# A change to a kernel

A Trainium2 kernel in raw Bass. Each change is traced through the code before it is run; then its result is given, and at the end why.

## The inputs

From the reference program:

~~~python
D_MODEL = 1024
BATCH = 1
SEQ = 256
DEPTH = 2
PLE_DIM = 256
N_EVEN = (DEPTH + 1) // 2
N_ODD = DEPTH // 2
DA_HEADS = 4
DA_HEAD_DIM = 64
DA_V_DIM = 2 * DA_HEAD_DIM
DA_QK_WIDTH = DA_HEADS * 2 * DA_HEAD_DIM
DA_WIDTH = DA_HEADS * DA_V_DIM
ROPE_THETA = 500000.0
ROT_DIM = DA_HEAD_DIM // 4
Q_BLOCK = 128
SC_WIDTH = 512
SC_WIDTH_CONV = 3
EVEN_IN_WIDTH = 3 * DA_QK_WIDTH // 2 * 2 // 2 * 0 + DA_QK_WIDTH * 2 + DA_WIDTH + 3 * SC_WIDTH
GM_WIDTH = D_MODEL
GM_GROUPS = 8
GM_GROUP_CH = GM_WIDTH // GM_GROUPS
GM_CHUNK = 128
D_FF = 2816
N_EXPERTS = 8
TOP_K = 2
MOE_BLOCK = 256
RMS_EPS = 1e-6
LN_EPS = 1e-5
HEAD_DIM = 64
D_MIX = D_MODEL
N_MIXERS = 4
N_GROUP_HEADS = D_MIX // (N_MIXERS * HEAD_DIM)
QB = 128
NEG = -1e30
TINY = 1e-30
BIG = 1e9
SWA_HEADS = N_GROUP_HEADS
SWA_KV_HEADS = 2
SWA_WINDOW = 128
MLA_HEADS = N_GROUP_HEADS
MLA_Q_RANK = 3 * D_MODEL // 16
MLA_KV_RANK = D_MODEL // 8
MLA_NOPE = 64
MLA_ROPE = 32
MLA_V = 64
ROPE_THETA_2 = 10000.0
NSA_CMP_LEN = 32
def setup_inputs(seed=0):
    out = dict(first_inputs(seed))
    for name, value in second_inputs(seed + 1).items():
        if name != "x":
            out[name + "_2"] = value
    return out
def setup_inputs(seed=0):
    import zlib
    import numpy as np
    out = dict(_drawn_inputs(seed))
    spreads = {}
    factors = {'ln_ple': 3.44,
     'c_ln_b': 4.944,
     'norm_mix_g_2': 8.0,
     'norm_mlp_g_2': 4.542,
     'b_ada_2': 2.674,
     'swa_sinks_2': 28.112,
     'mla_q_norm_g_2': 8.0,
     'mla_kv_norm_g_2': 8.0,
     'nsa_cmp_pos_k_2': 8.0,
     'nsa_cmp_pos_v_2': 31.15,
     'nsa_cmp_k_w1_2': 4.334,
     'nsa_cmp_k_w2_2': 4.198,
     'final_norm_g_2': 8.293}
    for name, (base, spread) in spreads.items():
        noise = np.random.default_rng([zlib.crc32(name.encode()), seed]).standard_normal(out[name].shape)
        drawn = base * np.exp(spread * noise) if base else spread * noise
        out[name] = jnp.asarray(drawn.astype(out[name].dtype))
    for name, factor in factors.items():
        out[name] = (out[name] * factor).astype(out[name].dtype)
    return out
~~~

## The kernel

This version passes the check below. Parts that the changes do not touch are left out, as marked.

~~~python
import math
from contextlib import ExitStack
import numpy as np
import concourse.bass as bass
from concourse import mybir
F32 = mybir.dt.float32
I32 = mybir.dt.int32
U32 = mybir.dt.uint32
ALU = mybir.AluOpType
ACT = mybir.ActivationFunctionType
AX = mybir.AxisListType
P = 128
D = 1024
S = 256
KT = D // P
QB = S // P
BANK = 512
SLOT = 2048
RING = 11
F1 = 2816
NE = 8
J1 = F1 // 256
F2 = 4 * D
J2 = F2 // 256
# ... lines 25 to 39 left out
W_FFN0 = W_OUT0 + 4
W_PLE0 = W_FFN0 + 3 * J1
W_CIN = W_PLE0 + 5
W_COUT = W_CIN + 8
W_MOE = W_COUT + 4
W_PLE1 = W_MOE + 3 * J1 * NE
W_BLK = W_PLE1 + 5
B_ADAC, B_ADAR, B_IN, B_V, B_CMP, B_SMALL, B_OUT, B_MLP = 0, 16, 24, 33, 35, 37, 38, 42
B_ALL = B_MLP + 2 * J2
SLOTS = W_BLK + 2 * B_ALL
COLS = {}
# ... lines 51 to 57 stand in the diff
NCOLS = _at
DBG = None
NORMS = ["mix0", "ffn0", "ple0", "mix1", "ffn1", "ple1", "b0mix", "b0mlp", "b1mix", "b1mlp"]
def attention_groups(block_layer):
    if block_layer is None:
# ... lines 63 to 66 left out
GROUP_BASE = [0, 4, 16]
def swiglu_up(j):
    return 3 * j if j else 1
def mlp_up(j):
    return 2 * j - 1 if j else 0
def build(nc, a, out):
    stream, consts, pos, lam_in, ln_rows, w_s, sinks, bada_rows, fin_row, x_in = (
        a[n] for n in ("stream", "consts", "pos", "lam", "ln_rows", "w_s", "sinks", "bada_rows", "fin_row", "x"))
    with ExitStack() as ctx:
        def sb(name, shape, dt=F32):
            return ctx.enter_context(nc.sbuf_tensor(name, shape, dt))
        def sem(name):
            return ctx.enter_context(nc.semaphore(name))
        ps = ctx.enter_context(nc.psum_tensor("ps", [P, 8, BANK], F32))
        ring = sb("ring", [P, RING, SLOT])
        resid = sb("resid", [P, QB, D])
        xT = sb("xT", [P, KT, S])
        rows = sb("rows", [P, QB, D])
        catT = sb("catT", [P, KT, S])
        arena = sb("arena", [P, 8192])
        score = sb("score", [P, 2, 4, S + 1])
        probT = sb("probT", [P, 2, 8, P])
        grow = sb("grow", [P, 2, D])
# ... lines 90 to 96 stand in the diff
        csilu = sb("csilu", [P, KT])
        ada = sb("ada", [P, 32])
        modg = sb("modg", [P, 2, 8])
        lam = sb("lam", [P, 8])
        lamv = sb("lamv", [P, 4 * 64])
        sink = sb("sink", [P, 2, 4])
        sub8 = sb("sub8", [P, 1])
        bn = sb("bn", [P, 2, 2, 6])
        mv = sb("mv", [P, 2, 2])
        posi = sb("posi", [P, S], I32)
        gates = sb("gates", [P, QB, 16])
        top = sb("top", [P, QB, 8])
# ... lines 109 to 114 stand in the diff
        def col(name, a=0, n=None):
            lo, hi = COLS[name]
            return con[:, lo + a:(lo + a + n if n is not None else hi)]
        ident = col("ident")
        zqk = arena[:, 0:2048].rearrange("p (t s) -> p t s", s=S)
        zbch = arena[:, 2048:5120].rearrange("p (t s) -> p t s", s=S)
        v1 = arena[:, 5120:6144].rearrange("p (b n) -> p b n", b=QB)
        cos0, sin0 = arena[:, 6144:6400], arena[:, 6400:6656]
        ang, turns = arena[:, 6656:6912], arena[:, 6912:7168]
        u_rows = arena[:, 0:2048].rearrange("p (b n) -> p b n", b=QB)
# ... lines 125 to 132 stand in the diff
        km = arena[:, 6656:7680].rearrange("p (h s) -> p h s", h=4)
        vm = arena[:, 7680:8192].rearrange("p (b n) -> p b n", b=QB)
        flat0 = score[:, 0].rearrange("p a b -> p (a b)")
        flat1 = score[:, 1].rearrange("p a b -> p (a b)")
        blk = flat1[:, 0:2 * 16 * NCMP].rearrange("p (v l n) -> p v l n", v=2, n=NCMP)
        acth = catT[:, 0:4].rearrange("p (q a) s -> p q (a s)", q=2)
        hidT = catT[:, 4:8].rearrange("p (q a) s -> p q (a s)", q=2)
        def bank(b, n=1):
            return ps[:, b:b + n, :].rearrange("p b n -> p (b n)")
        landed = [sem(f"landed{r}") for r in range(RING)]
        slot_done = sem("slot_done")
# ... lines 144 to 148 left out
        consts_made = sem("consts_made")
# ... lines 150 to 173 left out
        resid_ready = sem("resid_ready")
        act_ready = sem("act_ready")
        hid_ready = sem("hid_ready")
# ... lines 177 to 179 left out
        ws_masked = sem("ws_masked")
        spatial_ready = sem("spatial_ready")
        spatial_gated = sem("spatial_gated")
# ... lines 183 to 193 stand in the diff
        squares_ready = sem("squares_ready")
        latsum_ready = sem("latsum_ready")
        latms_ready = sem("latms_ready")
# ... lines 197 to 207 left out
        sink_ready = sem("sink_ready")
        dve_step = sem("dve_step")
        act_step = sem("act_step")
# ... lines 211 to 216 stand in the diff
            return ap.unsqueeze(1).broadcast_to([ap.shape[0], n, ap.shape[1]])
        block = ctx.enter_context(nc.Block())
        @block.sync
        def _(sp):
# ... lines 221 to 231 stand in the diff
            sp.wait_ge(resid_ready, 12)
            sp.dma_start(out.rearrange("(b p) n -> p b n", p=P), rows[:, :, :]).then_inc(out_done, 16)
            sp.wait_ge(out_done, 16)
        @block.tensor
        def _(pe):
            def slot(n):
                pe.wait_ge(landed[n % RING], 16 * (n // RING + 1))
                return ring[:, n % RING, :]
# ... lines 240 to 249 left out
            def tiles(n0, count, job0, fresh):
                for s in range(count):
# ... lines 252 to 258 left out
                    last.then_inc(slot_done, 1)
            def row_product(n0, src, b0):
                for s in range(4):
# ... lines 262 to 269 left out
                    last.then_inc(slot_done, 1)
            def value_rows(n0):
                for s in range(2):
# ... lines 273 to 278 left out
                    last.then_inc(slot_done, 1)
# ... lines 280 to 287 left out
            def attention(layer):
                groups = attention_groups(layer)
                base = GROUP_BASE[0 if layer is None else layer + 1]
# ... lines 291 to 367 left out
            def up(slots, j, ready):
                if j >= 2:
                    pe.wait_ge(hid_ready, ready(j - 2))
                for get, b in slots:
                    w = get()
                    for i in range(2):
                        for k in range(KT):
                            last = pe.matmul(ps[:, b, i * S:(i + 1) * S], w[:, k, i * P:(i + 1) * P],
                                             xT[:, k, :], start=k == 0, stop=k == KT - 1)
                    last.then_inc(slot_done, 1)
            def down(get, j, ready, first, final):
                pe.wait_ge(hid_ready, ready(j))
                w = get()
                for kk in range(2):
                    for t in range(QB):
                        for half in range(2):
# ... lines 384 to 410 stand in the diff
            rowsT(0)
            tiles(W_QK, 4, 0, True)
            tiles(W_BCH, 6, 4, False)
            value_rows(W_V)
            pe.wait_ge(projT_kept, 10)
            for t in range(8):
                last = pe.matmul(ps[:, t // 2, (t % 2) * S:(t % 2 + 1) * S], col("rot0"), zqk[:, t, :],
# ... lines 418 to 422 left out
            pe.wait_ge(heads_ready, 1)
            cat_transpose(4)
            pe.wait_ge(catT_kept, 2)
# ... lines 426 to 432 stand in the diff
                for k in range(2):
                    for t in range(QB):
                        for half in range(2):
                            a = (2 * layer + k) * S + t * P
                            last = pe.matmul(ps[:, 2 * t + half, :], col("ple", a, P),
                                             w[:, k, half * BANK:(half + 1) * BANK], start=k == 0, stop=k == 1)
                last.then_inc(slot_done, 1)
# ... lines 440 to 442 left out
            row_product(W_CIN, xT, 0)
            row_product(W_CIN + 4, xT, 4)
# ... lines 445 to 457 left out
            rowsT(4)
            for t in range(QB):
                for k in range(KT):
# ... lines 461 to 484 stand in the diff
                n0 = W_BLK + l * B_ALL
                pe.wait_ge(csilu_ready, 2)
                pe.wait_ge(resid_ready, 7 + 2 * l)
                for s in range(16):
                    w = slot(n0 + B_ADAC + s).rearrange("p (k n) -> p k n", k=KT)
                    for i in range(2):
                        for k in range(KT):
                            last = pe.matmul(ps[:, 0, 2 * s + i:2 * s + i + 1], w[:, k, i * P:(i + 1) * P],
                                             csilu[:, k:k + 1], start=k == 0, stop=k == KT - 1)
                    last.then_inc(slot_done, 1)
                for s in range(8):
                    w = slot(n0 + B_ADAR + s).rearrange("p (k n) -> p k n", k=2)
                    for kk in range(2):
                        for half in range(2):
                            k = 2 * (s % 4) + kk
# ... lines 500 to 502 left out
                    last.then_inc(slot_done, 1)
# ... lines 504 to 520 left out
                for which in range(2):
# ... lines 522 to 525 left out
                    last.then_inc(slot_done, 1)
# ... lines 527 to 544 left out
                pe.matmul(ps[0:NCMP, 7, 64:128], hidc[:, 1, 0:NCMP], cv2, start=True, stop=True)\
                    .then_inc(slot_done, 1)
                pe.wait_ge(mlaheads_kept, l + 1)
                pe.wait_ge(gates_ready, l + 1)
                for h in range(4):
                    pe.matmul(ps[:, 2 + h // 2, (h % 2) * S:(h % 2 + 1) * S], col("rotm"), qm[:, h, :],
                              start=True, stop=True)
                last = pe.matmul(ps[:, 1, 0:S], col("rotm"), zT[:, T_KPE, :], start=True, stop=True)
                last.then_inc(mlarot_ready, 1)
                pe.wait_ge(mla_ready, l + 1)
                pe.wait_ge(cmp_kept, l + 1)
                attention(l)
                pe.wait_ge(mixed_kept, GROUP_BASE[1 + l] + 12)
                cat_transpose(8)
# ... lines 559 to 575 stand in the diff
            steps = [0]
            def link(ins):
                steps[0] += 1
                ins.then_inc(dve_step, 1)
                dve.wait_ge(dve_step, steps[0])
            roots = [0]
            def root(src, n, scale, eps):
                dve.tensor_scalar(stat[:, 0:n], src, scale, eps, ALU.mult, ALU.add).then_inc(root_asked, 1)
                roots[0] += 1
                dve.wait_ge(root_ready, roots[0])
            def norm_rows():
                for t in range(QB):
                    link(dve.tensor_tensor_reduce(out=rows[:, t, :], in0=resid[:, t, :], in1=resid[:, t, :],
                                                  scale=1.0, scalar=0.0, op0=ALU.mult, op1=ALU.add,
# ... lines 590 to 607 left out
            def gain(k):
                return col("gain", 8 * k, 8)
            def add_branch(gate=None):
                for t in range(QB):
                    for half in range(2):
                        c = slice(half * BANK, (half + 1) * BANK)
                        src = ps[:, 4 + 2 * t + half, :]
                        if gate is not None:
                            link(dve.tensor_tensor(rows[:, t, c], src, gate[:, c], ALU.mult))
                            src = rows[:, t, c]
                        ins = dve.tensor_tensor(resid[:, t, c], resid[:, t, c], src, ALU.add)
                        if (t, half) == (1, 1):
                            ins.then_inc(resid_ready, 1)
                        else:
                            link(ins)
            def attention(layer):
                groups = attention_groups(layer)
                base = GROUP_BASE[0 if layer is None else layer + 1]
                def soften(i):
# ... lines 627 to 637 left out
                    else:
                        table = {"swa": col("window", qb * S, kw), "nsac": col("nsac", qb * NCMP, NCMP)}
                        first = {"swa": 0, "moba": 2}.get(kind, 1)
# ... lines 641 to 652 left out
                    dve.tensor_tensor(sc, sc, bc(m, sc.shape[2]), ALU.subtract).then_inc(shifted, 1)
                def finish(i):
# ... lines 655 to 676 left out
                    if kind.startswith("nsa"):
# ... lines 678 to 682 left out
                        if kind == "nsac":
                            link_kept(dve.tensor_tensor(dst, src, bc(coef, 64), ALU.mult), g)
                        else:
                            tmp = catT[:, 0, :].rearrange("p (u n) -> p u n", u=4)
                            link_kept(dve.tensor_tensor(tmp, src, bc(coef, 64), ALU.mult), g)
                            link(dve.tensor_tensor(dst, dst, tmp, ALU.add))
                    else:
                        dve.wait_ge(mixed_ready, g + 1)
                        link_kept(dve.tensor_tensor(dst, src, bc(rden, 64), ALU.mult), g)
                soften(0)
                for i in range(len(groups)):
                    if i + 1 < len(groups):
                        soften(i + 1)
                    finish(i)
# ... lines 697 to 716 stand in the diff
            magic = 1.5 * 2.0 ** 23
            link(dve.tensor_scalar(turns, ang, 1.0 / (2 * math.pi), magic, ALU.mult, ALU.add))
            link(dve.tensor_scalar(turns, turns, -magic, None, ALU.add))
# ... lines 720 to 722 left out
            for c in (c1, c2, c3):
                link(dve.scalar_tensor_tensor(out=ang, in0=turns, scalar=-c, in1=ang, op0=ALU.mult, op1=ALU.add))
# ... lines 725 to 728 left out
            dve.tensor_scalar(turns, turns, -1.0, math.pi / 2, ALU.mult, ALU.add).then_inc(angles_ready, 1)
            for i in range(2):
                link(dve.tensor_tensor_reduce(out=rows[:, 0, 0:64], in0=lamv[:, 128 * i:128 * i + 64],
# ... lines 732 to 741 left out
            dve.tensor_copy(c_all[:, :, :], bc(csilu[:, :], P)).then_inc(csilu_ready, 1)
# ... lines 743 to 749 left out
            dve.tensor_tensor(zqk, zqk, rtmp, ALU.add).then_inc(roped, 1)
# ... lines 751 to 775 left out
            dve.wait_ge(slot_done, W_OUT0 + 4)
            add_branch()
            dve.wait_ge(resid_ready, 1)
# ... lines 779 to 781 left out
            dve.wait_ge(slot_done, W_FFN0 + 3 * J1)
            add_branch()
            dve.wait_ge(resid_ready, 2)
            def ple(layer, n):
                for t in range(QB):
                    for half in range(2):
# ... lines 788 to 791 left out
                        if (t, half) == (1, 1):
                            ins.then_inc(resid_ready, 1)
                            dve.wait_ge(resid_ready, n)
# ... lines 795 to 808 left out
            for t in range(QB):
# ... lines 810 to 812 left out
                dve.tensor_tensor(v_rows[:, t, :], v_rows[:, t, :], ln_b, ALU.add).then_inc(vn_ready, 1)
# ... lines 814 to 823 left out
            dve.wait_ge(slot_done, W_COUT + 4)
            add_branch()
            dve.wait_ge(resid_ready, 4)
# ... lines 827 to 829 left out
            for t in range(QB):
                link(dve.max(top[:, t, :], logit[:, t, :]))
                link(dve.max_index(topi[:, t, :], top[:, t, :], logit[:, t, :]))
                link(dve.tensor_copy(route[:, t, 0, :], topi[:, t, :]))
                ins = dve.tensor_tensor(route[:, t, 1, 0:1], top[:, t, 1:2], top[:, t, 0:1], ALU.subtract)
# ... lines 835 to 838 left out
            for t in range(QB):
                e = route[:, t, 1, 1:2]
                link(dve.tensor_scalar(route[:, t, 1, 2:3], e, 1.0, None, ALU.add))
                link(dve.reciprocal(route[:, t, 1, 3:4], route[:, t, 1, 2:3]))
# ... lines 843 to 864 stand in the diff
            norm_rows()
            dve.wait_ge(rows_scaled, 14)
            dve.wait_ge(fin_in, 16)
            for t in range(QB):
                ins = dve.tensor_tensor(resid[:, t, :], rows[:, t, :], ln_g, ALU.mult)
                if t == 0:
                    link(ins)
            ins.then_inc(resid_ready, 1)
            dve.wait_ge(resid_ready, 7)
            for l in range(2):
                n0 = W_BLK + l * B_ALL
                dve.wait_ge(slot_done, n0 + B_ADAR)
                link(dve.tensor_tensor(ada[:, :], ps[:, 0, 0:32], col("bada", 32 * l, 32), ALU.add))
# ... lines 878 to 881 left out
                dve.wait_ge(slot_done, n0 + B_IN)
# ... lines 883 to 888 left out
                dve.tensor_tensor(flat0[:, 0:3 * S], arena[:, T_CKV * S:(T_CKV + 3) * S],
                                  arena[:, T_CKV * S:(T_CKV + 3) * S], ALU.mult).then_inc(squares_ready, 1)
# ... lines 891 to 912 left out
                cm, sm = col("cosm"), col("sinm")
                tmp = flat0[:, 0:4 * S].rearrange("p (h s) -> p h s", h=4)
                link(dve.tensor_tensor(tmp, bank(2, 2).rearrange("p (h s) -> p h s", h=4), rep(sm, 4), ALU.mult))
                link(dve.tensor_tensor(qm, qm, rep(cm, 4), ALU.mult))
                link(dve.tensor_tensor(qm, qm, tmp, ALU.add))
# ... lines 918 to 920 left out
                link(dve.tensor_tensor(kpe, kpe, flat0[:, 0:S], ALU.add))
                dve.tensor_copy(km[64:128, :, :], rep(kpe[64:128], 4)).then_inc(mla_ready, 1)
                attention(l)
                dve.wait_ge(slot_done, n0 + B_OUT + 4)
# ... lines 925 to 931 stand in the diff
                add_branch(grow[:, 1, :])
                dve.wait_ge(resid_ready, 9 + 2 * l)
            norm_rows()
# ... lines 935 to 937 left out
            for t in range(QB):
                ins = dve.tensor_tensor(rows[:, t, :], rows[:, t, :], fin, ALU.mult)
                if t == 0:
                    link(ins)
            ins.then_inc(resid_ready, 1)
        @block.scalar
        def _(act):
            steps = [0]
            def link(ins):
                steps[0] += 1
                ins.then_inc(act_step, 1)
                act.wait_ge(act_step, steps[0])
            act.dma_start(con[:, :], consts).then_inc(consts_in, 16)
            act.dma_start(resid[:, :, :], x_in.rearrange("(b p) n -> p b n", p=P)).then_inc(consts_in, 16)
# ... lines 952 to 958 left out
            act.activation(csilu[:, :], col("c"), ACT.Silu).then_inc(csilu_ready, 1)
# ... lines 960 to 964 left out
            def keep_tiles(dst, count, n0):
                for s in range(count):
                    act.wait_ge(slot_done, n0 + s + 1)
                    act.activation(dst[:, 2 * s:2 * s + 2, :].rearrange("p a s -> p (a s)"),
                                   ps[:, s % 4, :], ACT.Copy).then_inc(projT_kept, 1)
            def attention(layer):
                groups = attention_groups(layer)
                base = GROUP_BASE[0 if layer is None else layer + 1]
# ... lines 973 to 980 left out
                def keep(i):
# ... lines 982 to 988 left out
                    act.activation(probT[0:kp, g % 2, 0:4 * nkb, :].rearrange("p a b -> p (a b)"),
                                   bank(4, 2)[0:kp, 0:4 * nkb * P], ACT.Copy).then_inc(probT_kept, 1)
# ... lines 991 to 995 left out
            def keep_cat(count, before, gain=None):
                for n in range(count):
                    act.wait_ge(catT_ready, before + n + 1)
                    t, half = (n, 0) if count == 2 else (n // 2, n % 2)
                    act.activation(catT[:, 4 * half:4 * half + 4, t * P:(t + 1) * P],
                                   ps[:, 4 + 2 * t + half, :].rearrange("p (f s) -> p f s", f=4),
                                   ACT.Copy, scale=1.0 if gain is None else gain).then_inc(catT_kept, 1)
            def activations(j, done, func, paired):
                act.wait_ge(slot_done, done)
                act.activation(acth[:, j % 2, :], ps[:, (2 if paired else 1) * (j % 2), :], func)\
                    .then_inc(act_ready, 1)
            keep_tiles(zqk, 4, W_QK)
            keep_tiles(zbch, 6, W_BCH)
            act.wait_ge(slot_done, W_V + 2)
            act.activation(v1.rearrange("p b n -> p (b n)"), bank(4, 2), ACT.Copy).then_inc(vrows_kept, 1)
# ... lines 1011 to 1014 left out
            act.wait_ge(slot_done, W_OUT0)
# ... lines 1016 to 1018 left out
            def ple(layer):
                act.wait_ge(slot_done, (W_PLE0, W_PLE1)[layer] + 5)
                for b in range(4):
                    act.activation(rows[:, b // 2, (b % 2) * BANK:(b % 2 + 1) * BANK], ps[:, 4 + b, :], ACT.Sigmoid)\
                        .then_inc(ple_gated, 1)
            ple(0)
            for part, dst in enumerate((u_rows, v_rows)):
                act.wait_ge(slot_done, W_CIN + 4 * part + 4)
                for b in range(4):
                    act.activation(dst[:, b // 2, (b % 2) * BANK:(b % 2 + 1) * BANK], ps[:, 4 * part + b, :], ACT.Gelu)\
                        .then_inc(gelu_done, 1)
            keep_cat(4, 2)
# ... lines 1031 to 1039 stand in the diff
                if l == 1:
                    act.wait_ge(resid_ready, 9)
                    act.dma_start(grow[:, :, :].rearrange("p a n -> p (a n)"), bada_rows[1].partition_broadcast(P))\
                        .then_inc(bada_in, 16)
                n0 = W_BLK + l * B_ALL
                keep_tiles(zT, 9, n0 + B_IN)
                act.wait_ge(slot_done, n0 + B_CMP)
                act.activation(v2.rearrange("p b n -> p (b n)"), bank(4, 2), ACT.Copy).then_inc(vrows_kept, 1)
# ... lines 1048 to 1053 left out
                link(act.activation(qm.rearrange("p h s -> p (h s)"), bank(2, 2), ACT.Copy))
                link(act.activation(km[0:64].rearrange("p h s -> p (h s)"), bank(4, 2)[0:64], ACT.Copy))
                act.activation(vm.rearrange("p b n -> p (b n)"), bank(6), ACT.Copy).then_inc(mlaheads_kept, 1)
                act.wait_ge(slot_done, n0 + B_SMALL)
                act.activation(hidc[:, :, 0:NCMP], ps[:, 7, 0:32].rearrange("p (v n) -> p v n", v=2)[:, :, 0:NCMP],
                               ACT.Gelu_apprx_tanh).then_inc(cmpact_ready, 1)
                act.wait_ge(slot_done, n0 + B_OUT)
                link(act.activation(kcmp[:, 0:NCMP], ps[:, 7, 32:32 + NCMP], ACT.Copy))
                act.activation(vcmp[0:NCMP, :], ps[0:NCMP, 7, 64:128], ACT.Copy).then_inc(cmp_kept, 1)
# ... lines 1063 to 1066 left out
            act.wait_ge(slot_done, SLOTS)
# ... lines 1068 to 1070 left out
        def _(pool):
# ... lines 1072 to 1074 left out
            for n, w in enumerate(widths):
                if n == 5:
                    pool.wait_ge(ln_in, 16 * 3)
                    pool.affine_select(out=ws, in_=ws, pattern=[[0, 8], [1, P]], compare_op=ALU.is_ge, fill=0.0,
                                       base=0, channel_multiplier=-1).then_inc(ws_masked, 1)
# ... lines 1080 to 1101 left out
def lay_out(i):
# ... lines 1103 to 1119 left out
    for l in range(2):
# ... lines 1121 to 1127 left out
        at = 0
# ... lines 1129 to 1167 left out
    stream = np.stack(slots)
# ... lines 1169 to 1171 left out
    con = {}
# ... lines 1173 to 1178 left out
    half = 8
# ... lines 1180 to 1186 left out
    con["iota"] = np.tile(np.arange(8, dtype=f), (P, 1))
    con["c"] = colvec(np.asarray(i["c_2"])[0])
    ba = np.asarray(i["b_ada_2"])
    con["bada"] = np.concatenate([colvec(ba[l, n * D:(n + 1) * D]) for l in range(2) for n in (0, 1, 3, 4)], 1)
    qg, kg = np.asarray(i["mla_q_norm_g_2"]), np.asarray(i["mla_kv_norm_g_2"])
    mlag = np.zeros((P, 6), f)
# ... lines 1193 to 1196 left out
    con["mlag"] = mlag
    con["pos"] = np.concatenate([np.asarray(i[n])[l].reshape(16, P).T for l in range(2)
                                 for n in ("nsa_cmp_pos_k_2", "nsa_cmp_pos_v_2")], 1)
    t = np.arange(S)
    cend = np.arange(NCMP) * 16 + 31
# ... lines 1202 to 1207 stand in the diff
            rot0[64 * h + d + half, 64 * h + d] = -1
            rot0[64 * h + d, 64 * h + d + half] = 1
    for d in range(16):
        rotm[64 + d + 16, 64 + d] = -1
        rotm[64 + d, 64 + d + 16] = 1
    con["rot0"], con["rotm"] = rot0, rotm
    fr = np.float32(10000.0) ** (-np.arange(16, dtype=f) / np.float32(16))
    ang = (t.astype(f)[:, None] * fr[None, :]).astype(np.float64)
    cosm, sinm = np.ones((P, S), f), np.zeros((P, S), f)
    for r in (64, 80):
        cosm[r:r + 16] = np.cos(ang).T
        sinm[r:r + 16] = np.sin(ang).T
    con["cosm"], con["sinm"] = cosm, sinm
# ... lines 1221 to 1253 left out
~~~

## The check

Each version is built for the chip and then run in the instruction-level simulator with its race detector on. The run must end, and the outputs must be finite and agree with the reference within bounds. A version can fail by a data race, a semaphore race, a deadlock, NaN or inf, wrong values, a read of memory that it has not written, or a refusal by the build. The simulator fills memory that was never written with NaN and refuses most reads of bytes that still belong to an earlier tile. The race detector takes semaphore waits and drains, with what follows from them, as order. Queue order serves between TensorE's matmuls and transposes, except in the row-tile case below; on another engine it does not order a compute instruction's write after an earlier compute instruction's read, whatever the distance. It also counts as data races, when nothing orders them, two engines on one PSUM bank and 32-partition quadrant, reads included; two matmuls from different row tiles of one tiling mode into one bank and quadrant; and two Pool instructions in which different Q7 cores both read or both write the same 16 partitions, the cores being counted from each operand's start partition. A wait on an engine's compute instruction covers its earlier compute instructions. Most reads of SBUF or PSUM bytes last written under another tensor's name are refused, padding included.

## Change 1, to the kernel above

~~~diff
--- before.py
+++ after.py
@@ -51,7 +51,7 @@
 _at = 0
 for _n, _w in [("gain", 80), ("subln", 1), ("conv", 12), ("invf", 1), ("bs", 8), ("router", 64),
                ("iota", 8), ("c", 8), ("bada", 64), ("mlag", 6), ("pos", 64), ("nsac", 2 * NCMP),
-               ("ident", P), ("rot0", P), ("rotm", P), ("cosm", S), ("sinm", S),
+               ("ident", P), ("before", P), ("slot", 2 * P), ("rot0", P), ("rotm", P), ("cosm", S), ("sinm", S),
                ("alibi", 2 * S), ("causal", 2 * S), ("window", 2 * S), ("ple", 4 * S)]:
     COLS[_n] = (_at, _at + _w)
     _at += _w
@@ -90,7 +90,6 @@
         c_all = sb("c_all", [P, KT, P])
         con = sb("con", [P, NCOLS])
         ones = sb("ones", [P, P])
-        zeros = sb("zeros", [P, P])
         stat = sb("stat", [P, 16])
         neghalf = sb("neghalf", [P, 8])
         soft = sb("soft", [P, 2, 4, 4])
@@ -109,6 +108,10 @@
         topi = sb("topi", [P, QB, 8], U32)
         route = sb("route", [P, QB, 4, 8])
         logit = sb("logit", [P, QB, 8])
+        member = sb("member", [P, QB, NE])
+        place = sb("place", [P, QB, NE])
+        most = sb("most", [P, 8])
+        most_i = sb("most_i", [P, 1], I32)
         hidc = sb("hidc", [P, 2, 16])
         kcmp = sb("kcmp", [P, 16])
         vcmp = sb("vcmp", [P, 64])
@@ -125,8 +128,13 @@
         v_rows = arena[:, 2048:4096].rearrange("p (b n) -> p b n", b=QB)
         ln_g, ln_b = arena[:, 4096:5120], arena[:, 5120:6144]
         ws = arena[:, 6144:7168].rearrange("p (g t) -> p g t", g=8)
-        egate = arena[:, 0:2048].rearrange("p (e s) -> p e s", e=NE)
-        ediag = arena[:, 2048:4096].rearrange("p (b e s) -> p b e s", b=QB, e=NE)
+        sel = arena[:, 0:256].rearrange("p (b c) -> p b c", b=QB)
+        selg = arena[:, 256:512].rearrange("p (b c) -> p b c", b=QB)
+        selT = arena[:, 512:768].rearrange("p (b s) -> p b s", b=QB)
+        y_rows = arena[:, 1024:2048]
+        act_rows = arena[:, 2048:2560].rearrange("p (q n) -> p q n", q=2)
+        hid_rows = arena[:, 2560:3072].rearrange("p (q n) -> p q n", q=2)
+        hidE = arena[:, 3072:3584].rearrange("p (q k c) -> p q k c", q=2, k=2)
         zT = arena[:, 0:NT * S].rearrange("p (t s) -> p t s", s=S)
         v2 = arena[:, 4608:5632].rearrange("p (b n) -> p b n", b=QB)
         qm = arena[:, 5632:6656].rearrange("p (h s) -> p h s", h=4)
@@ -183,11 +191,27 @@
         logits_ready = sem("logits_ready")
         route_asked = sem("route_asked")
         route_exp = sem("route_exp")
-        ediag_ready = sem("ediag_ready")
-        egate_ready = sem("egate_ready")
-        egate_kept = sem("egate_kept")
-        egated = sem("egated")
-        moe_ready = sem("moe_ready")
+        member_ready = sem("member_ready")
+        ranks_ready = sem("ranks_ready")
+        routed = sem("routed")
+        moe_done = sem("moe_done")
+        class Pass:
+            def __init__(self, name, chunk, landed, done, first_slot):
+                self.chunk, self.landed, self.done, self.first = chunk, landed, done, first_slot
+                self.sel_ready = sem(name + "sel_ready")
+                self.gather_ready = sem(name + "gather_ready")
+                self.gathered = sem(name + "gathered")
+                self.selT_ready = sem(name + "selT_ready")
+                self.selT_kept = sem(name + "selT_kept")
+                self.act_ready = sem(name + "act_ready")
+                self.hid_ready = sem(name + "hid_ready")
+                self.hidT_ready = sem(name + "hidT_ready")
+                self.hidT_kept = sem(name + "hidT_kept")
+                self.y_kept = sem(name + "y_kept")
+                self.scattered = sem(name + "scattered")
+                self.merged = sem(name + "merged")
+        more_landed = [sem(f"more_landed{r}") for r in range(RING)]
+        more_done = sem("more_done")
         csilu_ready = sem("csilu_ready")
         mod_ready = sem("mod_ready")
         grow_ready = sem("grow_ready")
@@ -211,6 +235,11 @@
         pool_step = sem("pool_step")
         if DBG is not None:
             dbgs = sem("dbgs")
+        first_pass = Pass("moe_", 0, landed, slot_done, W_MOE)
+        second_pass = Pass("more_", 1, more_landed, more_done, 0)
+        def overflowing(eng):
+            eng.wait_ge(routed, 1)
+            return eng.value_load(most_i[0:1, 0:1], min_val=0, max_val=S) > P
         def bc(ap, n):
             return ap.unsqueeze(2).broadcast_to([ap.shape[0], ap.shape[1], n])
         def rep(ap, n):
@@ -221,11 +250,28 @@
             for r in range(RING):
                 sp.dma_start(ring[:, r, :], stream[r]).then_inc(landed[r], 16)
             laps = SLOTS // RING
-            with sp.Fori(1, laps) as lap:
+            moe0, moe1 = W_MOE // RING, (W_MOE + 3 * J1 * NE) // RING
+            assert W_MOE % RING == 0 and (3 * J1) % RING == 0
+            def laps_of(start, end):
+                with sp.Fori(start, end) as lap:
+                    for r in range(RING):
+                        sp.wait_ge(slot_done, lap * RING + (r + 1 - RING))
+                        sp.dma_start(ring[:, r, :],
+                                     stream[bass.ds(lap * RING + r, 1)].rearrange("a p n -> (a p) n"))\
+                            .then_inc(landed[r], 16)
+            laps_of(1, moe1)
+            with sp.If(overflowing(sp)):
+                sp.wait_ge(slot_done, moe1 * RING)
                 for r in range(RING):
-                    sp.wait_ge(slot_done, lap * RING + (r + 1 - RING))
-                    sp.dma_start(ring[:, r, :], stream[bass.ds(lap * RING + r, 1)].rearrange("a p n -> (a p) n"))\
-                        .then_inc(landed[r], 16)
+                    sp.dma_start(ring[:, r, :], stream[W_MOE + r]).then_inc(more_landed[r], 16)
+                with sp.Fori(1, moe1 - moe0) as lap:
+                    for r in range(RING):
+                        sp.wait_ge(more_done, lap * RING + (r + 1 - RING))
+                        sp.dma_start(ring[:, r, :],
+                                     stream[bass.ds(lap * RING + (W_MOE + r), 1)].rearrange("a p n -> (a p) n"))\
+                            .then_inc(more_landed[r], 16)
+                sp.wait_ge(more_done, (moe1 - moe0) * RING)
+            laps_of(moe1, laps)
             for n in range(laps * RING, SLOTS):
                 sp.wait_ge(slot_done, n + 1 - RING)
                 sp.dma_start(ring[:, n % RING, :], stream[n]).then_inc(landed[n % RING], 16)
@@ -384,27 +430,22 @@
                             last = pe.matmul(ps[:, 4 + 2 * t + half, :],
                                              hidT[:, j % 2, kk * S + t * P:kk * S + (t + 1) * P],
                                              w[:, kk, half * BANK:(half + 1) * BANK],
-                                             start=first and kk == 0, stop=final and kk == 1,
-                                             skip_group_check=not first and not final and open_group[0])
+                                             start=first and kk == 0, stop=final and kk == 1)
                 last.then_inc(slot_done, 1)
-            open_group = [False]
-            def wslot(r, gen, k):
+            def wslot(n, k):
                 def get():
-                    pe.wait_ge(landed[r], gen)
-                    return ring[:, r, :].rearrange("p (k n) -> p k n", k=k)
+                    return slot(n).rearrange("p (k n) -> p k n", k=k)
                 return get
-            def swiglu(n0, turn, step0, first, final):
-                def at(n, k):
-                    return wslot(n % RING, (turn * (3 * J1 // RING) + (n // RING + 1)) * 16, k)
+            def swiglu(n0):
+                n = n0
                 def ready(j):
-                    return turn * J1 + (step0 + j + 1)
-                n = n0
+                    return j + 1
                 for j in range(J1 + 1):
                     if j < J1:
-                        up([(at(n, KT), 2 * (j % 2)), (at(n + 1, KT), 2 * (j % 2) + 1)], j, ready)
+                        up([(wslot(n + i, KT), 2 * (j % 2) + i) for i in range(2)], j, ready)
                         n += 2
                     if j >= 1:
-                        down(at(n, 2), j - 1, ready, first and j == 1, final and j == J1)
+                        down(wslot(n, 2), j - 1, ready, j == 1, j == J1)
                         n += 1
             pe.wait_ge(consts_in, 16 * 6)
             pe.wait_ge(consts_made, 1)
@@ -426,7 +467,7 @@
             pe.wait_ge(conv_ready, 1)
             row_product(W_OUT0, catT, 4)
             rowsT(1)
-            swiglu(W_FFN0, 0, 0, True, True)
+            swiglu(W_FFN0)
             def ple(layer, n0):
                 row_product(n0, xT, 4)
                 w = slot(n0 + 4).rearrange("p (k n) -> p k n", k=2)
@@ -461,24 +502,74 @@
                     last = pe.matmul(ps[:, 0, t * 8:(t + 1) * 8], xT[:, k, t * P:(t + 1) * P],
                                      col("router", k * 8, 8), start=k == 0, stop=k == KT - 1)
             last.then_inc(logits_ready, 1)
-            pe.wait_ge(ediag_ready, 1)
+            pe.wait_ge(member_ready, 1)
+            pe.matmul(ps[:, 1, 0:8], col("before"), member[:, 0, :], start=True, stop=True)
+            pe.matmul(ps[:, 1, 8:16], col("before"), member[:, 1, :], start=True, stop=False)
+            pe.matmul(ps[:, 1, 8:16], ones[:, :], member[:, 0, :], start=False, stop=True)
             for t in range(QB):
-                for half in range(2):
-                    last = pe.matmul(ps[:, 2 * t + half, :], ones[:, :],
-                                     ediag[:, t, 4 * half:4 * half + 4, :].rearrange("p e s -> p (e s)"),
-                                     start=True, stop=True)
-            last.then_inc(egate_ready, 1)
-            pe.wait_ge(egate_kept, 4)
-            for b in range(4, 8):
-                pe.matmul(ps[:, b, :], zeros[:, :], xT[:, 0:2, :].rearrange("p a b -> p (a b)"),
-                          start=True, stop=False, skip_group_check=True)
-            open_group[0] = True
-            with pe.Fori(0, NE) as e:
-                swiglu(W_MOE, e, J1, False, False)
-            for b in range(4, 8):
-                last = pe.matmul(ps[:, b, :], zeros[:, :], xT[:, 0:2, :].rearrange("p a b -> p (a b)"),
-                                 start=False, stop=True, skip_group_check=True)
-            last.then_inc(moe_ready, 1)
+                last = pe.matmul(ps[:, 1, 16:24], ones[:, :], member[:, t, :], start=t == 0, stop=t == 1)
+            last.then_inc(ranks_ready, 1)
+            def experts(w):
+                with pe.Fori(0, NE) as e:
+                    pe.wait_ge(w.sel_ready, e + 1)
+                    for half in range(2):
+                        for i in range(4):
+                            f = 4 * half + i
+                            for t in range(QB):
+                                last = pe.matmul(ps[:, 6 + half, i * P:(i + 1) * P], rows[:, t, f * P:(f + 1) * P],
+                                                 sel[:, t, :], start=t == 0, stop=t == 1)
+                        last.then_inc(w.gather_ready, 1)
+                    for t in range(QB):
+                        last = pe.transpose(ps[:, 3, t * P:(t + 1) * P], selg[:, t, :], ident)
+                    last.then_inc(w.selT_ready, 1)
+                    pe.wait_ge(w.gathered, e * 2 + 2)
+                    def weights(i, k):
+                        pe.wait_ge(w.landed[i % RING],
+                                   16 * (e * (3 * J1 // RING) + (w.first // RING + i // RING + 1)))
+                        return ring[:, i % RING, :].rearrange("p (k n) -> p k n", k=k)
+                    def up(i, b, n0):
+                        m = weights(i, KT)
+                        for k in range(KT):
+                            last = pe.matmul(ps[:, b, n0:n0 + 256], xT[:, k, 0:P], m[:, k, :],
+                                             start=k == 0, stop=k == KT - 1)
+                        last.then_inc(w.done, 1)
+                    def turn(j):
+                        pe.wait_ge(w.hid_ready, e * J1 + (j + 1))
+                        for i in range(2):
+                            c = 256 * (j % 2) + i * P
+                            last = pe.transpose(ps[:, 2, c:c + P], hid_rows[:, j % 2, i * P:(i + 1) * P], ident)
+                        last.then_inc(w.hidT_ready, 1)
+                    def down(i, j):
+                        m = weights(i, 2)
+                        pe.wait_ge(w.hidT_kept, e * J1 + (j + 1))
+                        for kk in range(2):
+                            for half in range(2):
+                                last = pe.matmul(ps[:, 4 + half, :], hidE[:, j % 2, kk, :],
+                                                 m[:, kk, half * BANK:(half + 1) * BANK],
+                                                 start=j == 0 and kk == 0, stop=j == J1 - 1 and kk == 1)
+                        last.then_inc(w.done, 1)
+                    n = 0
+                    for j in range(J1 + 1):
+                        if j < J1:
+                            up(n, j % 2, 0)
+                        if j >= 1:
+                            turn(j - 1)
+                        if j < J1:
+                            up(n + 1, j % 2, 256)
+                            n += 2
+                        if j >= 1:
+                            down(n, j - 1)
+                            n += 1
+                    pe.wait_ge(w.selT_kept, e + 1)
+                    pe.wait_ge(w.y_kept, e * 2 + 2)
+                    for t in range(QB):
+                        for half in range(2):
+                            last = pe.matmul(ps[:, (6, 0)[t] + half, :], selT[:, t, :],
+                                             y_rows[:, half * BANK:(half + 1) * BANK], start=True, stop=True)
+                        last.then_inc(w.scattered, 1)
+            experts(first_pass)
+            with pe.If(overflowing(pe)):
+                experts(second_pass)
             rowsT(5)
             ple(1, W_PLE1)
             for l in range(2):
@@ -559,17 +650,16 @@
                 pe.wait_ge(catT_kept, 10 + 4 * l)
                 row_product(n0 + B_OUT, catT, 4)
                 rowsT(7 + 2 * l)
-                step0 = J1 + NE * J1 + l * J2
+                step0 = J1 + l * J2
                 def ready(j):
                     return step0 + j + 1
-                open_group[0] = False
                 n = n0 + B_MLP
                 for j in range(J2 + 1):
                     if j < J2:
-                        up([(wslot(n % RING, 16 * (n // RING + 1), KT), j % 2)], j, ready)
+                        up([(wslot(n, KT), j % 2)], j, ready)
                         n += 1
                     if j >= 1:
-                        down(wslot(n % RING, 16 * (n // RING + 1), 2), j - 1, ready, j == 1, j == J2)
+                        down(wslot(n, 2), j - 1, ready, j == 1, j == J2)
                         n += 1
         @block.vector
         def _(dve):
@@ -697,20 +787,15 @@
             def link_kept(ins, g):
                 ins.then_inc(mixed_kept, 1)
                 dve.wait_ge(mixed_kept, g + 1)
-            def hidden(j, ready, paired, gate=None):
+            def hidden(j, ready, paired):
                 dve.wait_ge(act_ready, ready(j))
                 p = j % 2
-                other = ps[:, 2 * p + 1, :] if paired else acth[:, p, :]
-                if gate is None:
-                    dve.tensor_tensor(hidT[:, p, :], acth[:, p, :], other, ALU.mult).then_inc(hid_ready, 1)
-                else:
-                    dve.tensor_tensor(acth[:, p, :], acth[:, p, :], other, ALU.mult).then_inc(egated, 1)
-                    dve.wait_ge(egated, gate[1](j))
-                    dve.tensor_tensor(hidT[:, p, :].rearrange("p (a s) -> p a s", a=2),
-                                      acth[:, p, :].rearrange("p (a s) -> p a s", a=2),
-                                      rep(gate[0], 2), ALU.mult).then_inc(hid_ready, 1)
-            dve.memset(ones[:, :], 1.0)
-            dve.memset(zeros[:, :], 0.0).then_inc(consts_made, 1)
+                other = acth[:, p, :]
+                if paired:
+                    dve.wait_ge(slot_done, W_FFN0 + swiglu_up(j) + 1)
+                    other = ps[:, 2 * p + 1, :]
+                dve.tensor_tensor(hidT[:, p, :], acth[:, p, :], other, ALU.mult).then_inc(hid_ready, 1)
+            dve.memset(ones[:, :], 1.0).then_inc(consts_made, 1)
             dve.wait_ge(consts_in, 16 * 6)
             link(dve.tensor_copy(ang, posi[:, :]))
             link(dve.tensor_scalar(ang, ang, col("invf"), None, ALU.mult))
@@ -843,22 +928,49 @@
                 link(dve.tensor_tensor(route[:, t, 1, 4:5], e, route[:, t, 1, 3:4], ALU.mult))
                 for n in range(2):
                     link(dve.tensor_scalar(route[:, t, 2 + n, :], col("iota"), route[:, t, 0, n:n + 1],
-                                           route[:, t, 1, 3 + n:4 + n], ALU.is_equal, ALU.mult))
+                                           None, ALU.is_equal))
+                ins = dve.tensor_tensor(member[:, t, :], route[:, t, 2, :], route[:, t, 3, :], ALU.add)
+                link(ins)
+                for n in range(2):
+                    link(dve.tensor_scalar(route[:, t, 2 + n, :], route[:, t, 2 + n, :], route[:, t, 1, 3 + n:4 + n],
+                                           None, ALU.mult))
                 link(dve.tensor_tensor(route[:, t, 2, :], route[:, t, 2, :], route[:, t, 3, :], ALU.add))
-                ins = dve.tensor_tensor(ediag[:, t], rep(ident, NE), bc(route[:, t, 2, :], P), ALU.mult)
-            ins.then_inc(ediag_ready, 1)
-            dve.wait_ge(egate_ready, 1)
-            for t in range(QB):
-                for half in range(2):
-                    dve.tensor_copy(egate[:, 4 * half:4 * half + 4, t * P:(t + 1) * P],
-                                    ps[:, 2 * t + half, :].rearrange("p (e s) -> p e s", e=4)).then_inc(egate_kept, 1)
-            dve.wait_ge(egate_kept, 4)
-            with dve.Fori(0, NE) as e:
-                for j in range(J1):
-                    hidden(j, lambda j: e * J1 + (J1 + j + 1), True,
-                           (arena[:, bass.ds(e * S, S)], lambda j: e * J1 + (j + 1)))
-            dve.wait_ge(moe_ready, 1)
-            add_branch()
+            dve.memset(most[:, 0:1], 0.0).then_inc(member_ready, 1)
+            dve.wait_ge(ranks_ready, 1)
+            link(dve.tensor_copy(place[:, :, :].rearrange("p b e -> p (b e)"), ps[:, 1, 0:16]))
+            link(dve.tensor_reduce(most[:, 0:1], ps[:, 1, 16:24], AX.X, ALU.max))
+            link(dve.tensor_copy(most_i[:, :], most[:, 0:1]))
+            link(dve.tensor_scalar(member[:, :, :], member[:, :, :], -1000.0, 1000.0, ALU.mult, ALU.add))
+            dve.tensor_tensor(place[:, :, :], place[:, :, :], member[:, :, :], ALU.add).then_inc(routed, 1)
+            dve.wait_ge(routed, 1)
+            def experts(w):
+                with dve.Fori(0, NE) as e:
+                    rank = col("slot", w.chunk * P, P)
+                    for t in range(QB):
+                        pl = place[:, t, bass.ds(e, 1)]
+                        dve.tensor_scalar(sel[:, t, :], rank, pl, None, ALU.is_equal)
+                        ins = dve.tensor_scalar(selg[:, t, :], rank, pl, route[:, t, 2, bass.ds(e, 1)],
+                                                ALU.is_equal, ALU.mult)
+                    ins.then_inc(w.sel_ready, 1)
+                    for half in range(2):
+                        dve.wait_ge(w.gather_ready, e * 2 + (half + 1))
+                        dve.tensor_tensor(xT[:, 4 * half:4 * half + 4, 0:P],
+                                          ps[:, 6 + half, :].rearrange("p (f c) -> p f c", f=4),
+                                          bc(gain(4)[:, 4 * half:4 * half + 4], P), ALU.mult).then_inc(w.gathered, 1)
+                    for j in range(J1):
+                        dve.wait_ge(w.act_ready, e * J1 + (j + 1))
+                        dve.wait_ge(w.done, e * (3 * J1) + (w.first + swiglu_up(j) + 1))
+                        dve.tensor_tensor(hid_rows[:, j % 2, :], act_rows[:, j % 2, :], ps[:, j % 2, 256:512], ALU.mult)\
+                            .then_inc(w.hid_ready, 1)
+                    for t in range(QB):
+                        dve.wait_ge(w.scattered, e * 2 + (t + 1))
+                        ins = dve.tensor_tensor(resid[:, t, :], resid[:, t, :], bank((6, 0)[t], 2), ALU.add)
+                    ins.then_inc(w.merged, 1)
+                    dve.wait_ge(w.merged, e + 1)
+            experts(first_pass)
+            with dve.If(overflowing(dve)):
+                experts(second_pass)
+            dve.memset(most[:, 1:2], 0.0).then_inc(resid_ready, 1)
             dve.wait_ge(resid_ready, 5)
             norm(5, gain(5))
             ple(1, 6)
@@ -925,7 +1037,7 @@
                 add_branch(grow[:, 0, :])
                 dve.wait_ge(resid_ready, 8 + 2 * l)
                 norm(7 + 2 * l, modg[:, 1, :], ada[:, 16:24])
-                base = J1 + NE * J1 + l * J2
+                base = J1 + l * J2
                 for j in range(J2):
                     hidden(j, lambda j: base + j + 1, False)
                 dve.wait_ge(slot_done, n0 + B_ALL)
@@ -1031,9 +1143,30 @@
             act.wait_ge(route_asked, 1)
             for t in range(QB):
                 act.activation(route[:, t, 1, 1:2], route[:, t, 1, 0:1], ACT.Exp).then_inc(route_exp, 1)
-            with act.Fori(0, NE) as e:
-                for j in range(J1):
-                    activations(j, e * (3 * J1) + (W_MOE + swiglu_up(j) + 1), ACT.Silu, True)
+            def experts(w):
+                with act.Fori(0, NE) as e:
+                    act.wait_ge(w.selT_ready, e + 1)
+                    act.activation(selT.rearrange("p b s -> p (b s)"), ps[:, 3, 0:256], ACT.Copy)\
+                        .then_inc(w.selT_kept, 1)
+                    def keep_hidT(j):
+                        act.wait_ge(w.hidT_ready, e * J1 + (j + 1))
+                        act.activation(hidE[:, j % 2].rearrange("p k c -> p (k c)"),
+                                       ps[:, 2, 256 * (j % 2):256 * (j % 2) + 256], ACT.Copy).then_inc(w.hidT_kept, 1)
+                    for j in range(J1):
+                        up_w1 = 3 * j - 1 if j else 0
+                        act.wait_ge(w.done, e * (3 * J1) + (w.first + up_w1 + 1))
+                        act.activation(act_rows[:, j % 2, :], ps[:, j % 2, 0:256], ACT.Silu).then_inc(w.act_ready, 1)
+                        if j >= 1:
+                            keep_hidT(j - 1)
+                    keep_hidT(J1 - 1)
+                    act.wait_ge(w.done, e * (3 * J1) + (w.first + 3 * J1))
+                    for half in range(2):
+                        act.activation(y_rows[:, half * BANK:(half + 1) * BANK], ps[:, 4 + half, :], ACT.Copy)\
+                            .then_inc(w.y_kept, 1)
+            experts(first_pass)
+            with act.If(overflowing(act)):
+                experts(second_pass)
+            act.wait_ge(resid_ready, 5)
             act.dma_start(ln_g, fin_row[0].partition_broadcast(P)).then_inc(fin_in, 16)
             ple(1)
             for l in range(2):
@@ -1202,6 +1335,8 @@
     dc = (t[:, None] - cend[None, :]).astype(f)
     con["nsac"] = np.where(dc >= 0, -dc, f(NEG)).reshape(2, P, NCMP).transpose(1, 0, 2).reshape(P, -1)
     con["ident"] = np.eye(P, dtype=f)
+    con["before"] = np.triu(np.ones((P, P), f), 1)
+    con["slot"] = np.tile(np.arange(2 * P, dtype=f), (P, 1))
     rot0, rotm = np.zeros((P, P), f), np.zeros((P, P), f)
     for h in range(2):
         for d in range(half):
~~~

### Trace

1. Inventory, in the diff's order.
- `COLS`: adds `before` (128 columns) and `slot` (256). `zeros` goes; `member`, `place`, `most`, `most_i` come.
- Arena: `egate`/`ediag` are replaced by `sel`, `selg`, `selT`, `y_rows`, `act_rows`, `hid_rows`, `hidE`.
- Semaphores: five removed; four added, two `Pass` sets of 12, `more_landed` (11), `more_done`.
- `overflowing` loads a register from `most_i` after `routed`.
- SP: laps split around the MoE, conditional second stream.
- PE: `wslot` simplified, `swiglu` for the FFN only, rank matmuls in bank 1, `experts`: up in banks 0/1, transposes in 2 and 3, down in 4/5, gather in 6/7, scatter in 6/7 and 0/1.
- DVE: `hidden` loses its gate, the routing is rewritten, `experts` added.
- ACT: `experts` added, `resid_ready` wait before the `ln_g` load.
- Host: `before` and `slot` matrices.

2. Space. The large tensors are ring 90112, five of 8192 each (resid, xT, rows, catT, grow), arena 32768, score 8224, probT 8192, c_all 4096. `con` is 4186 columns with NCMP = 15, 16744 bytes. With ones (512) and about 3900 of small tensors, the printed total is about 205.5 KB against about 212,800. Net growth is about 1.2 KB. The semaphore growth is 35 net.

3. SP stream. The printed slot widths give W_MOE = 66 if W_OUT0 = 12; the definitions are left out, but the assertion demands divisibility by 11. Then moe0 = 6, moe1 = 30. `laps_of(1, 30)` loads slots to 329. In the branch, `sp.wait_ge(slot_done, 330)` precedes the reload, and `more_done` reaches 24·11 = 264 = 3·11·8. Both counts agree. Afterwards lap 30, r = 0 waits `slot_done` 320, already met, and its ring slots were freed by the `more_done` wait. Without overflow the same wait protects the ring as before.

4. Routing. `member` is written by DVE with links, and `member_ready` is on the later memset; a wait covers earlier DVE work. PE writes bank 1, columns 0:24. The second group adds rows of block 0 with `ones` to block 1's strict prefix: columns 8:16 are `start=True` then `start=False`, with no other start in between. DVE overwrites `member` only after `ranks_ready`. Nonmembers get place + 1000, outside slots 0..255. `most` is at most 256, so two chunks suffice. `most_i` is read after `routed`, on the later DVE instruction. This closes.

5. FFN path. `hidden` with `paired` now waits `slot_done` at `W_FFN0 + swiglu_up(j) + 1`: 2, 4, 7. That is the completion of the second up slot, and it guards `ps[:, 2*p+1, :]`. `hid_ready` now counts J1 and then l·J2, and both `step0` and `base` were altered alike.

6. Expert counts, PE slot order. j = 0: `up(0, 0, 0)`, `up(1, 0, 256)`. j = 1: `up(2, 1, 0)`, `turn(0)`, `up(3, 1, 256)`, `down(4, 0)`. j = 2: `up(5, 0, 0)`, `turn(1)`, `up(6, 0, 256)`, `down(7, 1)`. j = 11: `turn(10)`, `down(32, 10)`. That makes 33 slots. ACT's `up_w1` is 0, 2, 5, and DVE's `swiglu_up(j)` is 1, 3, 6. Each matches its own slot, so no deadlock comes from these numbers.

7. Do the two halves of one up bank collide? The gate half is `ps[:, b, 0:256]` and the other half is `ps[:, b, 256:512]`, with b = j % 2 for both: one 2 KiB bank, all four quadrants. At e = 0, j = 0, ACT waits only `w.done` ≥ W_MOE + 1, then reads `ps[:, 0, 0:256]` for Silu. PE increments to that value at the end of `up(0, 0, 0)` and goes straight to `up(1, 0, 256)`. Its sole wait is `w.landed[1]` for the weight slot, which knows nothing of ACT. PE writes bank 0 while ACT may read bank 0.
The old ACT wait was `swiglu_up(j) + 1`, i.e. 2 at j = 0, and the halves lay in separate banks; both protections are gone here.

8. Could `turn` supply the order for later trips? At j = 1, `turn(0)` waits `w.hid_ready` ≥ 1. DVE's increment followed `w.act_ready` ≥ 1, the Silu of j = 0. The Silu of j = 1 would need `act_ready` 2, which nothing on PE has seen before `up(3, 1, 256)`. The `landed` wait does not help: SP waits `done` increments, which come from PE. At j = 10, `turn(9)` covers the Silu of j = 9 only. So every trip is unordered. The Trainium skill's PSUM page says a TensorE write and a ScalarE read on one bank and quadrant collide even at disjoint columns, raising an error without arbitration; the check counts that as a data race.

9. DVE's product reads `ps[:, j % 2, 256:512]` after the second up is done, and after `act_ready`, so it is ordered against ACT and PE. The next write of that bank, up(j + 2), follows `turn(j)`, which has waited for `hid_ready` of j.

10. Remaining banks. Bank 2: `turn(j)` follows `down(j-1)`, which waited `hidT_kept`. Bank 3: the next expert's transposes follow the PE's `selT_kept` wait. Banks 4/5: `y_kept` e·2 + 2 precedes the next expert. Banks 6/7: the gather is read before `gathered`, which PE awaits; the scatter is read before `merged`, and DVE makes the next `sel_ready` only after that. Banks 0/1 for t = 1 are written after all products, implied by `turn(10)`.

11. Remaining SBUF. `xT` for e + 1 is rewritten after `gather_ready`, which covers PE's earlier ups. `act_rows[j % 2]` is rewritten after up w1 of j + 2, itself after `hid_ready` of j. `selT` is rewritten after `selT_ready`, behind the previous scatter in PE order. New operands stay legal: two SBUF inputs or one PSUM input on DVE, and all begin at partition 0.

12. Weighing. Arithmetic, counts and space hold on the printed lines. The unordered pair in step 7, first met at expert 0, j = 0, exists on every schedule as a missing order, and it lies well before any output comparison. The forecast is a data race: ACT's Silu read against PE's write of the second half of the same PSUM bank.

Verdict before the run: it fails with a data race (chance of passing: 4 in 100).

### Result

The version failed with a data race.

~~~text
PsumBankConflict: PSUM bank conflict (core 0): Activation READ(ps) and the earlier PE WRITE(ps) both use PSUM bank 0, partitions 0-31, and nothing orders them: the earlier instruction is PE instruction #1031 and engine Activation is only synchronized with PE instructions through #1023.
Prior Instruction I-1650 :  PE Matmult out=[dt.float32@ps_set+256:[[4096, 128], [1, 256]]] in=[dt.float32@ring_set+3840:[[22528, 128], [1, 256]], dt.float32@xT_set+1792:[[2048, 128], [1, 128]]] start_tensor_calc=False stop_tensor_calc=True tile_size=(128, 128) tile_position=(0, 0)  update:S[slot_done]++1
Current Instruction I-6842 : ACT Activation wait:S[slot_done]>=R[Activation_tmp_6839] out=[dt.float32@arena_set+2048:[[8192, 128], [1, 256]]] in=[dt.float32@ps_set:[[4096, 128], [1, 256]], 0, 1, 0] func=ActivationFunctionType.Silu  update:S[moe_act_ready]++1
~~~

## Trying a fix

Step 7 found this fault: Activation is synchronized through PE #1023, the end of `up(0, 0, 0)`, while PE #1031 ends `up(1, 0, 256)` in the same bank 0. `up_w1` counts only the first slot; ACT must wait for the bank's second, as DVE does.

~~~diff
--- before.py
+++ after.py
@@ -1154,6 +1154,5 @@
                                        ps[:, 2, 256 * (j % 2):256 * (j % 2) + 256], ACT.Copy).then_inc(w.hidT_kept, 1)
                     for j in range(J1):
-                        up_w1 = 3 * j - 1 if j else 0
-                        act.wait_ge(w.done, e * (3 * J1) + (w.first + up_w1 + 1))
+                        act.wait_ge(w.done, e * (3 * J1) + (w.first + swiglu_up(j) + 1))
                         act.activation(act_rows[:, j % 2, :], ps[:, j % 2, 0:256], ACT.Silu).then_inc(w.act_ready, 1)
                         if j >= 1:
~~~

The count becomes 2, 4, 7, so both halves of the bank are written before Silu reads it. The next write there, the first up of j + 2, follows `turn(j)`, whose `hid_ready` implies that Silu. No cycle arises: `turn(j - 1)` and the second up precede `down` in PE order and need nothing of Silu j. Space is unchanged. What remains is a fault that the first one hid, in the branches or in left-out lines. Chance of passing: 85 in 100.

The patched version passed the check.

The run confirms that waiting for the second up closes the race and brings no deadlock or count fault in this check; the patched version was not run on a chip. The patch cures the fault: both halves are complete before Silu reads either. It gives up the overlap of the Silu of j with the second up of j. DVE's wait on `w.done` before the product is now redundant, since `act_ready` implies it, and could go.

## Why change 1 failed

Two engines on one bank and quadrant have to be ordered, even on disjoint columns; the rule is in the check and on the Trainium skill's PSUM page. Before the change, separate banks and ACT's wait for the second up kept these accesses apart. By that page an overlap on a chip raises `PSUM_COLLISION` and mostly returns wrong data to the reader, so the fault is one that a chip can meet; it was not run there.

The trace in hindsight. Steps 7 and 8 decided it, and both hold: `landed` gives PE no order behind the Silu, and `turn(j - 1)` covers only the Silu of j - 1. The space total in step 2 rests on NCMP = 15, and 66 for W_MOE in step 3 on W_OUT0 = 12; both definitions are left out. The pass of the patched version settles the doubts on deadlock, counts, space and the other banks as far as this check reaches, because the patch changes only the count of ACT's wait before the Silu. Whether the check's inputs take the overflow branch is not printed, so the pass may not cover `second_pass`.

To carry over. When a change packs two matmul results into one PSUM bank and quadrant and lets another engine read the first early, check that PE's write of the second is ordered against that read; disjoint columns do not separate them.
